# A change to a kernel

A Trainium2 kernel in raw Bass. Each change is traced through the code before it is run; then its result is given, and at the end why.

## The inputs

From the reference program:

~~~python
D_MODEL = 1024
BATCH = 1
SEQ = 1024
DEPTH = 2
DEC_BATCH = 8
DEC_SEQ = 8
PAST_LEN = 8192
PAGE_SIZE = 128
N_MIXERS = 2
N_ATT_LAYERS = (DEPTH + 1) // 2
N_DN_LAYERS = DEPTH // 2
EPS = 1e-6
N_HEADS = 8
HEAD_DIM = D_MODEL // N_HEADS
N_KV_HEADS = 2
GROUP = N_HEADS // N_KV_HEADS
ATT_WIDTH = N_HEADS * HEAD_DIM
IDX_HEADS = 8
IDX_DIM = 64
TOPK_MAX = 256
Q_BLOCK = 128
ATT_SIZES = (ATT_WIDTH, N_KV_HEADS * HEAD_DIM, N_KV_HEADS * HEAD_DIM, IDX_HEADS * IDX_DIM, IDX_DIM, IDX_HEADS, ATT_WIDTH)
ATT_IN = 2 * ATT_WIDTH + 2 * N_KV_HEADS * HEAD_DIM + IDX_HEADS * IDX_DIM + IDX_DIM + IDX_HEADS
DN_HEADS = 8
DN_DK = 128
DN_DV = 128
DN_WIDTH = DN_HEADS * DN_DV
CONV_W = 4
CONV_DIM = 2 * DN_HEADS * DN_DK + DN_WIDTH
CHUNK = 64
DN_IN = CONV_DIM + DN_WIDTH + 2 * DN_HEADS
kernel_name = 'dsa_gated_deltanet_hybrid_step'
_drawn_inputs = setup_inputs
def setup_inputs(seed: int = 0) -> dict:
    key = jax.random.key(seed)
    ks = jax.random.split(key, 24)
    n_pages = PAST_LEN // PAGE_SIZE
    n_pool = (5 * DEC_BATCH * n_pages) // 4
    def nrm(k, shape, scale=1.0):
        return scale * jax.random.normal(k, shape, jnp.float32)
    page_table = jax.random.permutation(ks[7], n_pool)[: DEC_BATCH * n_pages].reshape(DEC_BATCH, n_pages).astype(jnp.int32)
    dt = jnp.exp(jax.random.uniform(ks[20], (N_DN_LAYERS, DN_HEADS), jnp.float32, np.log(1e-3), np.log(1e-1)))
    return {
        'x_prompt': nrm(ks[0], (BATCH, SEQ, D_MODEL)),
        'x_sample': nrm(ks[1], (DEC_BATCH, DEC_SEQ, D_MODEL)),
        'cache_k': nrm(ks[2], (n_pool, PAGE_SIZE, N_ATT_LAYERS, N_KV_HEADS, HEAD_DIM)),
        'cache_v': nrm(ks[3], (n_pool, PAGE_SIZE, N_ATT_LAYERS, N_KV_HEADS, HEAD_DIM)),
        'cache_idx_k': nrm(ks[4], (n_pool, PAGE_SIZE, N_ATT_LAYERS, IDX_DIM)),
        'state_dn_S': nrm(ks[5], (DEC_BATCH, N_DN_LAYERS, DN_HEADS, DN_DK, DN_DV), 0.1),
        'state_dn_conv': nrm(ks[6], (DEC_BATCH, N_DN_LAYERS, CONV_W - 1, CONV_DIM)),
        'page_table': page_table,
        'att_norm': 1.0 + nrm(ks[8], (N_ATT_LAYERS, D_MODEL), 0.05),
        'att_w_in': nrm(ks[9], (N_ATT_LAYERS, D_MODEL, ATT_IN), D_MODEL ** -0.5),
        'att_q_gain': 1.0 + nrm(ks[10], (N_ATT_LAYERS, HEAD_DIM), 0.05),
        'att_k_gain': 1.0 + nrm(ks[11], (N_ATT_LAYERS, HEAD_DIM), 0.05),
        'att_ik_gain': 1.0 + nrm(ks[12], (N_ATT_LAYERS, IDX_DIM), 0.05),
        'att_w_out': nrm(ks[13], (N_ATT_LAYERS, ATT_WIDTH, D_MODEL), ATT_WIDTH ** -0.5),
        'dn_norm': 1.0 + nrm(ks[14], (N_DN_LAYERS, D_MODEL), 0.05),
        'dn_w_in': nrm(ks[15], (N_DN_LAYERS, D_MODEL, DN_IN), D_MODEL ** -0.5),
        'dn_conv_w': nrm(ks[16], (N_DN_LAYERS, CONV_W, CONV_DIM), CONV_W ** -0.5),
        'dn_A_log': jnp.log(jax.random.uniform(ks[17], (N_DN_LAYERS, DN_HEADS), jnp.float32, 1.0, 16.0)),
        'dn_dt_bias': dt + jnp.log(-jnp.expm1(-dt)),
        'dn_o_gain': 1.0 + nrm(ks[18], (N_DN_LAYERS, DN_DV), 0.05),
        'dn_w_out': nrm(ks[19], (N_DN_LAYERS, DN_WIDTH, D_MODEL), DN_WIDTH ** -0.5),
    }
def setup_inputs(seed=0):
    import zlib
    import numpy as np
    out = dict(_drawn_inputs(seed))
    spreads = {}
    factors = {'att_q_gain': 8.0}
    for name, (base, spread) in spreads.items():
        noise = np.random.default_rng([zlib.crc32(name.encode()), seed]).standard_normal(out[name].shape)
        drawn = base * np.exp(spread * noise) if base else spread * noise
        out[name] = __import__('jax').numpy.asarray(drawn.astype(out[name].dtype))
    for name, factor in factors.items():
        out[name] = (out[name] * factor).astype(out[name].dtype)
    return out
~~~

## The kernel

This version passes the check below. Parts that the changes do not touch are left out, as marked.

~~~python
from contextlib import ExitStack
import numpy as np
import concourse.bass as bass
from concourse import mybir
F32 = mybir.dt.float32
I32 = mybir.dt.int32
U32 = mybir.dt.uint32
ALU = mybir.AluOpType
ACT = mybir.ActivationFunctionType
AX = mybir.AxisListType
P = 128
DM = 1024
# ... lines 13 to 22 left out
H, G, HD = 8, 2, 128
GRP = H // G
IH, ID = 8, 64
TOPK = 256
EPS = 1e-6
NB = SEQ // P
# ... lines 29 to 113 left out
def index_project(nc, env):
# ... lines 115 to 118 left out
    with ExitStack() as ctx:
        def sb(name, shape, dt=F32):
            return ctx.enter_context(nc.sbuf_tensor(name, shape, dt))
        def sem(name):
            return new_sem(nc, env, "ix_" + name)
# ... lines 124 to 151 left out
        tpb = ctx.enter_context(nc.psum_tensor("tp_x", [P, 2, 4, P], F32))
        ikp = ctx.enter_context(nc.psum_tensor("ik_ps", [P, 2, 512], F32))
        iqp = ctx.enter_context(nc.psum_tensor("iq_ps", [P, 2, 512], F32))
        ksp = ctx.enter_context(nc.psum_tensor("key_score", [P, 2, 512], F32))
# ... lines 156 to 159 left out
        ssx_ok, rsx_ok, xn_ok, tp_done, tp_evac = (sem(s) for s in ("ssx_ok", "rsx_ok", "xn_ok", "tp_done", "tp_evac"))
# ... lines 161 to 168 left out
        use, uses = {}, 0
# ... lines 170 to 178 left out
        def _(sp):
# ... lines 180 to 199 left out
            for n in range(NT):
                if n + XR < NT:
                    sp.wait_ge(tp_done, use["T", n] + 2)
# ... lines 203 to 248 left out
        def _(pe):
            def transposes_x(n):
                b = use["T", n]
                pe.wait_ge(xn_ok, n + 1)
                for u in range(2):
# ... lines 254 to 258 left out
                    ins.then_inc(tp_done, 1)
# ... lines 260 to 268 left out
            def transpose_ik(n):
# ... lines 270 to 274 left out
                pe.transpose(tpb[:, b % 2, 0, 0:m], ikk[rows(n), n % 2, :, :].rearrange("p a e -> p (a e)"), ident[0:m, 0:m]).then_inc(tp_done, 1)
# ... lines 276 to 315 left out
        def _(act):
# ... lines 317 to 324 left out
            def evac_x(n):
                b = use["T", n]
                m = NS if n == 0 else P
                for u in range(2):
                    act.wait_ge(tp_done, b + u + 1)
                    act.copy(xnT[:, 4 * u:4 * u + 4, cols(n)], tpb[:, (b + u) % 2, :, 0:m]).then_inc(tp_evac, 1)
            def take_keys(n):
# ... lines 332 to 335 left out
                act.copy(ikr[rows(n), n % 2, :], ikp[rows(n), n % 2, 0:ID]).then_inc(ik_taken, 1)
# ... lines 337 to 342 left out
            def evac_ik(n):
                b = use["I", n]
                m = NS if n == 0 else P
                act.wait_ge(tp_done, b + 1)
                act.copy(ikT[0:64, cols(n)], tpb[0:64, b % 2, 0, 0:m])
                act.copy(ikT_odd[64:P, cols(n)], tpb[64:P, b % 2, 0, 0:m]).then_inc(tp_evac, 1)
            def take_queries(r):
                a, e = cols(3 * r).start, cols(3 * r + 2).stop
                for g in range(4):
                    q = 4 * r + g
                    act.wait_ge(iq_done, q + 1)
                    act.copy(iqT[:, g, a:e], iqp[:, q % 2, 0:e - a]).then_inc(iq_ok, 1)
# ... lines 355 to 378 left out
        def _(dve):
# ... lines 380 to 385 left out
            def norm_ik(n):
                dve.wait_ge(rsi_ok, n + 1)
                if n >= 2:
                    dve.wait_ge(ik_out[n % 2], 16 * (n // 2))
                    dve.wait_ge(tp_done, use["I", n - 2] + 1)
# ... lines 391 to 458 left out
def sample_scores(nc, env):
# ... lines 460 to 463 left out
    with ExitStack() as ctx:
        def sb(name, shape, dt=F32):
            return ctx.enter_context(nc.sbuf_tensor(name, shape, dt))
        def sem(name):
            return new_sem(nc, env, name)
# ... lines 469 to 472 left out
        tps = ctx.enter_context(nc.psum_tensor("tps", [P, 2, 4, P], F32))
        sps = ctx.enter_context(nc.psum_tensor("sps", [P, 2, CW], F32))
        rps = ctx.enter_context(nc.psum_tensor("rps", [P, 2, CW], F32))
        mps = ctx.enter_context(nc.psum_tensor("mps", [P, 512], F32))
# ... lines 477 to 546 left out
        def _(act):
            def keys_out(j):
# ... lines 549 to 551 left out
                act.copy(kTs[:, j % 2, :], tps[:, j % 2, :, :].rearrange("p a b -> p (a b)")).then_inc(kT_ok, 1)
# ... lines 553 to 558 left out
            def scores_out(c):
                act.wait_ge(red_done, DB * (c + 1))
                act.copy(in_turn(c), rps[:, c % 2, :].rearrange("p (r j) -> p r j", r=4)).then_inc(sc_ok, 1)
# ... lines 562 to 577 left out
def head_project(nc, env, between):
# ... lines 579 to 581 left out
    with ExitStack() as ctx:
        def sb(name, shape, dt=F32):
            return ctx.enter_context(nc.sbuf_tensor(name, shape, dt))
        def sem(name):
            return new_sem(nc, env, "hp_" + name)
# ... lines 587 to 599 left out
        tpb = ctx.enter_context(nc.psum_tensor("tpb", [P, 2, 4, P], F32))
        acc = ctx.enter_context(nc.psum_tensor("acc", [P, ACC, 512], F32))
        ident, xnT, wa, kT, kTn, v_nat = (keep[k] for k in ("ident", "xnT", "w_kvq", "kT", "kT_new", "v_nat"))
        wa_in, wb_in = env["wa_in"], [sem(f"wb_in{c}") for c in range(3)]
        const_in, gains_ok, pool_chain = sem("const_in"), sem("gains_ok"), sem("pool_chain")
        tp_done, tp_evac, mm_done, raw_ok, ssh_ok, rsh_ok, tanh_ok, acc_rd, nat_ok = (
            sem(s) for s in ("tp_done", "tp_evac", "mm_done", "raw_ok", "ssh_ok", "rsh_ok", "tanh_ok", "acc_rd", "nat_ok"))
# ... lines 607 to 634 left out
        def _(sp):
# ... lines 636 to 638 left out
            def store(n):
# ... lines 640 to 644 left out
                sp.dma_start(d["v_all"][out, :], v_nat[q, n, :]).then_inc(st[par], 16)
# ... lines 646 to 661 left out
        def _(pe):
# ... lines 663 to 676 left out
            def turn(n, u):
# ... lines 678 to 685 left out
                ins.then_inc(tp_done, 1)
# ... lines 687 to 700 left out
        def _(act):
# ... lines 702 to 705 left out
            def take(n, c):
# ... lines 707 to 709 left out
                if c == 0:
                    if n > 1:
                        act.wait_ge(st[par], 16 * NST * (n // 2))
                    act.copy(v_nat[q, n, :], src[:, 256:512])
                    ins = act.copy(raw[q, par, DM:QK], src[:, 0:256])
                else:
                    ins = act.copy(raw[q, par, (c - 1) * 512:c * 512], src)
# ... lines 717 to 735 left out
            def evac(n, u):
# ... lines 737 to 739 left out
                act.wait_ge(tp_done, k + 1)
                src = tpb[:, k % 2, :, q]
                if u < 2:
                    ins = act.copy(qTb[:, 4 * u:4 * u + 4, q], src)
                else:
                    dst = kTn[:] if n == 0 else kT[:, :, (n - 1) * P:n * P]
                    ins = act.copy(dst, src[:, 0:2, :])
                ins.then_inc(tp_evac, 1)
            for c in range(3):
                take(0, c)
                take(1, c)
            squares(0)
            squares(1)
            for c in (3, 4):
                tanh(0, c)
                tanh(1, c)
                evac(0, c - 3)
            evac(0, 2)
            for n in range(2, m):
                for c in range(NC):
                    if c < 3:
                        take(n, c)
                    else:
                        tanh(n, c)
                    if 1 <= c <= 3:
                        evac(n - 1, c - 1)
                    if c == 2:
                        squares(n)
            for u in range(3):
                evac(m - 1, u)
        @block.vector
        def _(dve):
            dve.wait_ge(const_in, 32)
            dve.tensor_scalar(gqs[:], gq[:], HD ** -0.5, None, ALU.mult).then_inc(gains_ok, 1)
            dve.wait_ge(gains_ok, 1)
            topk = prompt_topk(keep, junk, dve, env["topk_chain"]["link"])
            topk(*TOPK_IN["heads"])
            def norms(n):
                q, par = rows(n), n % 2
                dve.wait_ge(rsh_ok, n + 1)
                for h in range(H + G):
                    r = raw[q, par, h * HD:(h + 1) * HD]
                    ins = dve.scalar_tensor_tensor(r, r, rsh[q, par, h:h + 1], (gqs if h < H else gk)[q, :], ALU.mult, ALU.mult)
                ins.then_inc(nat_ok, 1)
            def gate(n, c):
                q = rows(n)
                v = sgate[q, n % 2, (c - 3) * 512:(c - 2) * 512]
                dve.wait_ge(tanh_ok, gate_at[n, c])
                dve.scalar_tensor_tensor(v, v, 1.0, acc[q, at[n, c] % ACC, :], ALU.add, ALU.mult).then_inc(acc_rd, 1)
            norms(0)
            norms(1)
            for c in (3, 4):
                gate(0, c)
                gate(1, c)
            parts, (u0, u1) = 2 * (m - 3), TOPK_IN["heads_late"]
            search = 2 * (u1 - u0)
            def beside(k):
                a, e = ((search + 3 * NX_P) * q // parts for q in (k, k + 1))
                topk(u0 + min(a, search) // 2, u0 + min(e, search) // 2)
                between(dve, max(a - search, 0) // 3, max(e - search, 0) // 3)
            for n in range(2, m):
                k = 2 * (n - 2)
                if n < m - 1:
                    beside(k)
                norms(n)
                if n < m - 1:
                    beside(k + 1)
                gate(n, 3)
                gate(n, 4)
def extraction(env, sem):
    keep = env["keep"]
    scores, top_v, top_i = keep["scores"], keep["top_v"], keep["top_i"]
    state = {}
    def run(dve, first, last):
        link = state.setdefault("link", chain(dve, sem))
        for n in range(first, last):
            r = n // 3
            v = top_v[:, 8 * r:8 * r + 8]
            if n % 3 == 0:
                link(dve.max(v, scores[:]))
            elif n % 3 == 1:
                dve.max_index(top_i[:, 8 * r:8 * r + 8], v, scores[:])
            else:
                link(dve.match_replace(scores[:], v, scores[:], -3e38))
    return run
def prompt_attend(nc, env, between):
    d, keep = env["dram"], env["keep"]
# ... lines 827 to 833 stand in the diff
            return ctx.enter_context(nc.sbuf_tensor(name, shape, dt))
        def sem(name):
            return new_sem(nc, env, name)
        q, gate, x, og = (keep["first_blk"][k] for k in ("q", "gate", "x", "og"))
        lm = sb("lm", [P, LR, SEQ])
        mx = sb("mx_blk", [P, H])
        nmx = sb("nmx_blk", [P, H])
        rs = sb("rs_blk", [P, H])
        ri = sb("ri_blk", [P, H])
        pT = sb("pT_blk", [P, 2, NB, P])
        ogT = sb("ogT_blk", [P, H, P])
        ring = ctx.enter_context(nc.psum_tensor("ring", [P, 2, SEQ], F32))
        tpb = ctx.enter_context(nc.psum_tensor("tp_blk", [P, 2, 4, P], F32))
        ops = ctx.enter_context(nc.psum_tensor("o_blk", [P, 2, 512], F32))
        nxt, ss, rss = keep["dn_ahead"], keep["dn_ss"], keep["dn_rs"]
        mhalf = sb("mhalf_pa", [P, 1])
        x1_in, ss_ok, rs_ok, xn_ok = [env["stores"]["dx_in0"], env["stores"]["dx_in1"]], *(env["stores"][k] for k in ("dss_ok", "drs_ok", "dxn_ok"))
        gx_in = sem("gx_in")
        half_ok = sem("half_pa")
        once = env["stores"]["pa_once"]
        q_in, g_in, xb_in = ([s, sem(t)] for s, t in zip(env["first_blk"], ("q_in1", "g_in1", "xb_in1")))
        ring_done = sem("ring_done")
        lm_ok = sem("lm_ok")
        y_ok = sem("y_ok")
        exp_ok = sem("p_ok")
# ... lines 859 to 864 stand in the diff
        uses = [("l", 0), ("l", 1)]
        turns = []
        for s in range(NH + 1):
            i, h = divmod(s, H)
            if s + 2 < NH:
                uses.append(("l", s + 2))
            if (h == OG_AT and 1 <= i) or s == NH:
                turns.append(("og", i - 1 if s < NH else NB - 1))
            if (h == Y_AT and 1 <= i) or s == NH:
                uses.append(("y", i - 1 if s < NH else NB - 1))
            if s < NH:
                turns.append(("p", s))
        at = {u: n for n, u in enumerate(uses)}
        tp_at, n = {}, 0
        for t in turns:
            tp_at[t] = n
            n += 2 if t[0] == "og" else (t[1] // H + 4) // 4
        def tiles(hc):
            return hc // H + 1
        def turned(t):
            return tp_at[t] + (2 if t[0] == "og" else (tiles(t[1]) + 3) // 4)
        block = ctx.enter_context(nc.Block())
        @block.sync
        def _(sp):
            def rows(i):
                return slice((i + 1) * P, (i + 2) * P)
            def load_q(i):
                sp.dma_start(q[:, i % 2, :, :].rearrange("p a b -> p (a b)"), d["qT_d"][rows(i), :]).then_inc(q_in[i % 2], 16)
            def load_gate(i):
                sp.dma_start(gate[:, i % 2, :], d["gate_d"][rows(i), :]).then_inc(g_in[i % 2], 16)
            def load_x(i):
                sp.dma_start(x[:, i % 2, :], d["x_all"][rows(i), :]).then_inc(xb_in[i % 2], 16)
            load_q(1)
            load_gate(1)
            load_x(1)
            sp.dma_start(wo[:], d["att_w_out"].rearrange("l (h p) n -> p (l h) n", p=P)).then_inc(once, 16)
            for i in range(NB):
                if i + 2 < NB:
                    sp.wait_ge(ring_done, at["l", i * H + H - 1] + 1)
                    load_q(i + 2)
                    sp.wait_ge(og_ok, (i + 1) * H)
                    load_gate(i + 2)
                sp.wait_ge(y_ok, i + 1)
                sp.dma_start(d["y1_d"][(i + 1) * P:(i + 2) * P, :], x[:, i % 2, :]).then_inc(y_out[i % 2], 16)
                if i + 2 < NB:
                    sp.wait_ge(y_out[i % 2], 16 * (i // 2 + 1))
                    load_x(i + 2)
                if i < 2:
                    sp.dma_start(nxt[:, i, :], d["y1_d"][rows(i), :]).then_inc(x1_in[i], 16)
                if i == NORM_AT - 2:
                    sp.wait_ge(ss_ok, 2)
                    sp.dma_start(nxt[:, 2, :], d["dn_norm"][0:1, :].partition_broadcast(P)).then_inc(gx_in, 16)
                    sp.dma_start(keep["w_z0"][:], d["dn_w_in"].rearrange("l (k p) n -> p (l k) n", p=P)[:, :, CONV:CONV + 512]).then_inc(env["stores"]["wz_in0"], 16)
            for u in range(2):
                sp.wait_ge(y_out[u], 16 * (NB // 2))
        @block.gpsimd
        def _(pool):
            pool.memset(mhalf[:], -0.5).then_inc(half_ok, 1)
            pool.wait_ge(half_ok, 1)
            for t in range(2):
                pool.wait_ge(ss_ok, t + 1)
                pool.tensor_scalar(ss[:, t, :], ss[:, t, :], 1.0 / DM, EPS, ALU.mult, ALU.add).then_inc(half_ok, 1)
                pool.wait_ge(half_ok, t + 2)
                pool.tensor_tensor(rss[:, t, :], ss[:, t, :], mhalf[:], ALU.pow).then_inc(rs_ok, 1)
        @block.tensor
        def _(pe):
            def claim(u):
                n = at[u]
                if n >= 2:
                    kind, k = uses[n - 2]
                    pe.wait_ge(lm_ok if kind == "l" else y_ok, k + 1)
                return ring[:, n % 2, :]
            def logits(hc):
                i, h = divmod(hc, H)
                if h == 0:
                    pe.wait_ge(q_in[i % 2], 16 * (i // 2 + 1))
                dst = claim(("l", hc))
                for a in range(0, (i + 1) * P, 512):
                    w = min(512, (i + 1) * P - a)
                    ins = pe.matmul(dst[:, a:a + w], q[:, i % 2, h, :], kT[:, h // GRP, a:a + w], start=True, stop=True)
                ins.then_inc(ring_done, 1)
            def turn(t, src, count):
                for n in range(0, count, 4):
                    b = tp_at[t] + n // 4
                    if b >= 2:
                        pe.wait_ge(tp_evac, b - 1)
                    for k in range(n, min(n + 4, count)):
                        ins = pe.transpose(tpb[:, b % 2, k - n, :], src[:, k * P:(k + 1) * P], ident[:])
                    ins.then_inc(tp_done, 1)
            def turn_probs(hc):
                pe.wait_ge(exp_ok, hc + 1)
                turn(("p", hc), lm[:, hc % LR, :], tiles(hc))
            def weigh(hc):
# ... lines 958 to 964 stand in the diff
                ins.then_inc(o_done, 1)
            def turn_out(i):
                pe.wait_ge(og_ok, (i + 1) * H)
                turn(("og", i), og[:, i % 2, :], H)
            def out_proj(i):
                dst = claim(("y", i))
                pe.wait_ge(tp_evac, turned(("og", i)))
                if i == 0:
                    pe.wait_ge(once, 16)
                for a in range(0, DM, 512):
                    for h in range(H):
                        ins = pe.matmul(dst[:, a:a + 512], ogT[:, h, :], wo[:, h, a:a + 512], start=(h == 0), stop=(h == H - 1))
                ins.then_inc(ring_done, 1)
            logits(0)
            logits(1)
            for hc in range(NH):
                i, h = divmod(hc, H)
                if hc + 2 < NH:
                    logits(hc + 2)
                if i >= 1 and h == OG_AT:
                    turn_out(i - 1)
                if i >= 1 and h == Y_AT:
                    out_proj(i - 1)
                turn_probs(hc)
                if hc >= 1:
                    weigh(hc - 1)
            weigh(NH - 1)
            turn_out(NB - 1)
            out_proj(NB - 1)
        @block.scalar
        def _(act):
            def exps(hc):
                h, w = hc % H, tiles(hc) * P
                act.wait_ge(lm_ok, hc + 1)
                act.activation(lm[:, hc % LR, 0:w], lm[:, hc % LR, 0:w], ACT.Exp, bias=nmx[:, h:h + 1],
                               accum_out=rs[:, h:h + 1]).then_inc(exp_ok, 1)
            def evac(t, count, dst):
                for n in range(0, count, 4):
                    b, m = tp_at[t] + n // 4, min(4, count - n)
                    act.wait_ge(tp_done, b + 1)
                    out, src = dst[:, n:n + m, :].rearrange("p a b -> p (a b)"), tpb[:, b % 2, 0:m, :].rearrange("p a b -> p (a b)")
                    ins = act.mul(out, src, 0.5) if t[0] == "og" else act.copy(out, src)
                    ins.then_inc(tp_evac, 1)
            def out_turned(i):
# ... lines 1009 to 1014 stand in the diff
                if hc + 1 < NH:
                    exps(hc + 1)
                if i == SQUARE_AT and h in (6, 7):
                    t = h - 6
                    act.wait_ge(x1_in[t], 16)
                    if t == 1:
                        act.wait_ge(ss_ok, 1)
                    act.activation(nxt[:, 2, :], nxt[:, t, :], ACT.Square, accum_out=ss[:, t, :]).then_inc(ss_ok, 1)
# ... lines 1023 to 1030 stand in the diff
            link = chain(dve, dv)
            def masked(hc):
                i, h = divmod(hc, H)
                w = tiles(hc) * P
                dve.wait_ge(ring_done, at["l", hc] + 1)
                if hc >= LR:
                    dve.wait_ge(tp_done, turned(("p", hc - LR)))
                link(dve.tensor_tensor_reduce(lm[:, hc % LR, 0:w], ring[:, at["l", hc] % 2, 0:w], key_mask[:, KM[i]:KM[i] + w],
                                              1.0, -3e38, ALU.add, ALU.max, mx[:, h:h + 1]))
                dve.tensor_scalar(nmx[:, h:h + 1], mx[:, h:h + 1], -1.0, None, ALU.mult).then_inc(lm_ok, 1)
            def normed(hc):
# ... lines 1042 to 1053 stand in the diff
                dve.wait_ge(xb_in[i % 2], 16 * (i // 2 + 1))
                dve.wait_ge(ring_done, at["y", i] + 1)
# ... lines 1056 to 1062 stand in the diff
            for hc in range(NH):
                i, h = divmod(hc, H)
                if hc + 2 < NH:
                    masked(hc + 2)
                if i >= 1 and h == RES_AT:
                    residual(i - 1)
                if hc >= 2:
                    normed(hc - 2)
                if i == NORM_AT and h in (6, 7):
                    t = h - 6
                    dve.wait_ge(rs_ok, t + 1)
                    dve.wait_ge(gx_in, 16)
                    dve.scalar_tensor_tensor(nxt[:, t, :], nxt[:, t, :], rss[:, t, :], nxt[:, 2, :], ALU.mult, ALU.mult).then_inc(xn_ok, 1)
                between(dve, NX_P + int((NX_B - NX_P) * ahead / total + 0.5), NX_P + int((NX_B - NX_P) * (ahead + span(hc)) / total + 0.5))
                ahead += span(hc)
            normed(NH - 2)
            normed(NH - 1)
            residual(NB - 1)
class Ring:
    def __init__(self, size, uses):
        self.size, self.uses, self.at, self.turn, seen = size, uses, {}, {}, {}
        for n, (key, reader) in enumerate(uses):
            seen[id(reader)] = seen.get(id(reader), 0) + 1
            self.at[key], self.turn[key] = n, seen[id(reader)]
    def slot(self, key):
        return self.at[key] % self.size
    def claim(self, pe, key):
        n = self.at[key]
        if n >= self.size:
            before, reader = self.uses[n - self.size]
            pe.wait_ge(reader, self.turn[before])
        return n % self.size
    def filled(self, key):
        return self.at[key] + 1
def dn_inputs(nc, env, between):
    d, keep = env["dram"], env["keep"]
    ident, xT = keep["ident"], keep["xT"]
    XR = 3
    CH = [(CONV, 512), (CONV + 512, 512), (CONV + 1024, 16)]
    with ExitStack() as ctx:
        def sb(name, shape, dt=F32):
            return ctx.enter_context(nc.sbuf_tensor(name, shape, dt))
        def sem(name):
            return new_sem(nc, env, name)
        wz_rest = keep["home"][:, 0:KT * 528].rearrange("p (k n) -> p k n", k=KT)
        ahead = keep["dn_ahead"]
        x = [ahead[:, 0, :], ahead[:, 1, :], sb("x_dn", [P, DM])[:]]
        junk = sb("junk_dn", [P, DM])
        gx = ahead[:, 2, :]
        go = sb("gain_o", [P, HD])
        th = sb("tanh_z", [P, 2, DM])
        gz = sb("gz", [P, 2, DM])
        ss, rs = keep["dn_ss"], keep["dn_rs"]
        mhalf = sb("mhalf_dn", [P, 1])
        acc_ch, mm_ch = keep["acc_ch"], env["mm_ch"]
        tpb = acc_ch[:].rearrange("p a (b c) -> p a b c", b=4)
        acc = ctx.enter_context(nc.psum_tensor("acc_dn", [P, 6, 512], F32))
        ba, al, dtb, w_ch, cw_n = (keep[k] for k in ("ba", "a_log", "dt_bias", "w_ch", "conv_w_nat"))
        once = sem("dn_once")
        wz_in = [env["stores"]["wz_in0"], sem("wz_in1"), sem("wz_in2")]
        x_in = [env["stores"]["dx_in0"], env["stores"]["dx_in1"], sem("dx_in2")]
        ss_ok, rs_ok, xn_ok = (env["stores"][k] for k in ("dss_ok", "drs_ok", "dxn_ok"))
        tp_done, tp_evac = sem("dtp_done"), sem("dtp_evac")
        mm_done, th_ok, gz_ok, ba_ok, z_rd = sem("dmm_done"), sem("dth_ok"), sem("dgz_ok"), sem("dba_ok"), sem("dz_rd")
        st = [env["stores"][f"z_out{u}"] for u in range(2)]
        pch = sem("pool_chain_dn")
        w_in, cw_in = env["w_ch_in"], env["cw_in"]
        block = ctx.enter_context(nc.Block())
        @block.sync
        def _(sp):
            def rows(n):
                return slice((n + 1) * P, (n + 2) * P)
            def load(n):
                sp.dma_start(x[n % XR], d["y1_d"][rows(n), :]).then_inc(x_in[n % XR], 16)
            def load_w(c):
                a, w = CH[c]
                sp.dma_start(wz_rest[:, :, a - CONV - 512:a - CONV - 512 + w],
                             d["dn_w_in"].rearrange("l (k p) n -> p (l k) n", p=P)[:, :, a:a + w]).then_inc(wz_in[c], 16)
            load_w(1)
            load(2)
# ... lines 1143 to 1146 left out
            for n in range(NB):
                if n + XR < NB:
                    sp.wait_ge(tp_done, 2 * (n + 1))
# ... lines 1150 to 1178 left out
        def _(pe):
            def turn(n):
                pe.wait_ge(xn_ok, n + 1)
                for u in range(2):
# ... lines 1183 to 1186 left out
                    ins.then_inc(tp_done, 1)
# ... lines 1188 to 1208 left out
        def _(act):
# ... lines 1210 to 1216 left out
            def evac(n):
                for u in range(2):
                    act.wait_ge(tp_done, 2 * n + u + 1)
                    act.copy(xT[:, 4 * u:4 * u + 4, n * P:(n + 1) * P], tpb[:, u, :, :]).then_inc(tp_evac, 1)
            evac(0)
            for n in range(NB):
# ... lines 1223 to 1232 left out
                act.copy(ba[:, n, :], acc[:, 3 * (n % 2) + 2, 0:16]).then_inc(ba_ok, 1)
# ... lines 1234 to 1247 left out
def conv_attend(nc, env, between):
    d, keep = env["dram"], env["keep"]
    ident, xT, kTn, cw, og = (keep[k] for k in ("ident", "xT", "kT_new", "conv_w", "og_s"))
# ... lines 1251 to 1273 left out
    with ExitStack() as ctx:
        def sb(name, shape, dt=F32):
            return ctx.enter_context(nc.sbuf_tensor(name, shape, dt))
        def sem(name):
            return new_sem(nc, env, name)
# ... lines 1279 to 1288 left out
        ri = sb("rev_i", [NS, TOPK])
# ... lines 1290 to 1328 left out
        pT = sb("pT", [P, 2, 3, P])
        acc, mm = keep["acc_ch"], env["mm_ch"]
        tpk = ctx.enter_context(nc.psum_tensor("tpk", [P, 2, 512], F32))
        ltp = ctx.enter_context(nc.psum_tensor("ltp", [P, 512], F32))
        lgt = ctx.enter_context(nc.psum_tensor("lgt", [P, 512], F32))
        op = ctx.enter_context(nc.psum_tensor("op", [P, 2, 512], F32))
# ... lines 1335 to 1394 left out
        def _(pool):
            pool.memset(xp[:], 0.0).then_inc(zero_ok, 1)
            pool.wait_ge(row_ok, 1)
            for j in range(NK + TU + AHEAD):
                if j < NK:
                    t, u = divmod(j, TU)
# ... lines 1401 to 1405 left out
                if v >= 0:
                    t, u = divmod(v, TU)
# ... lines 1408 to 1412 left out
        def _(pe):
# ... lines 1414 to 1439 left out
            def dots(j):
                t, u = divmod(j, TU)
# ... lines 1442 to 1464 left out
            def weigh(v):
                t, u = divmod(v, TU)
                if u == 0:
# ... lines 1468 to 1470 left out
                    pe.matmul(op[:, t % 2, 0:P], vnew[:, t, :], pT[0:32, t % 2, 2, :], start=True, stop=False, skip_group_check=True)
                if u % 8 == 0:
                    pe.wait_ge(v_in[v // 8 % 4], 16 * 8 * (t + 1))
                for g in range(G):
                    a = (u // 2) * H + g * GRP
                    ins = pe.matmul(op[:, t % 2, a:a + GRP], vg[:, v % VR, g * HD:(g + 1) * HD], pT[:, t % 2, u % 2, a:a + GRP],
# ... lines 1477 to 1514 left out
            def sample_out(c):
# ... lines 1516 to 1518 left out
                for h in range(H):
                    ins = pe.matmul(acc[0:NS, c, :], og[:, h, :], wo[c][:, h, :], start=(h == 0), stop=(h == H - 1))
# ... lines 1521 to 1526 left out
        def _(act):
            def take_half(c, s):
# ... lines 1529 to 1533 left out
                act.copy(xp[:, c % 2, 3 + s * 512:3 + (s + 1) * 512], acc[:, s, :]).then_inc(x_ok, 1)
                if s == 1:
                    act.wait_ge(x_ok, 2 * c + 2)
                    act.copy(tail[:, :, c], xp[:, c % 2, SEQ:]).then_inc(tail_ok, 1)
# ... lines 1538 to 1549 left out
            def keys_out(j):
# ... lines 1551 to 1553 left out
                act.copy(ktg[:, j % 2, :, :].rearrange("p a b -> p (a b)"), tpk[:, j % 2, 0:256]).then_inc(kT_ok, 1)
            def unit(j):
# ... lines 1556 to 1559 left out
                for t in range(NQT):
                    b = TU * (t + 1)
                    if j == b - 1:
# ... lines 1563 to 1565 left out
                        act.copy(lt[:].rearrange("p a b -> p (a b)"), ltp[:, 0:256]).then_inc(lt_ok, 1)
# ... lines 1567 to 1584 left out
            act.copy(nb[:], lgt[0:3 * NCH, 0:P]).then_inc(nb_ok, 1)
        @block.vector
        def _(dve):
# ... lines 1588 to 1609 left out
            def merged():
# ... lines 1611 to 1614 left out
                link(dve.tensor_copy(ri[:], idxf[NS:P, ::-1]))
                link(dve.tensor_tensor(take[:], idxf[0:NS, :], ri[:], ALU.is_lt))
# ... lines 1617 to 1620 left out
                link(dve.tensor_tensor(key[:], idxf[0:NS, :], ri[:], ALU.subtract))
                link(dve.tensor_tensor(key[:], key[:], take[:], ALU.mult))
                link(dve.tensor_tensor(key[:], key[:], ri[:], ALU.add))
# ... lines 1624 to 1676 left out
            def copy_probs(t):
# ... lines 1678 to 1680 left out
                dve.tensor_copy(pT[:, t % 2, 0:2, :].rearrange("p a b -> p (a b)"), lgt[:, 0:256])
                dve.tensor_copy(pT[0:32, t % 2, 2, :], lgt[0:32, 256:256 + P]).then_inc(pt_ok, 1)
            def gated(t):
                dve.wait_ge(v_read, TU * (t + 1))
                dve.tensor_tensor(og[:, :, t * QT:(t + 1) * QT], op[:, t % 2, 0:P].rearrange("p (q h) -> p h q", h=H),
# ... lines 1686 to 1735 left out
def dn_sample(nc, env):
# ... lines 1737 to 1745 left out
    with ExitStack() as ctx:
        def sb(name, shape, dt=F32):
            return ctx.enter_context(nc.sbuf_tensor(name, shape, dt))
        def sem(name):
            return new_sem(nc, env, "sm_" + name)
# ... lines 1751 to 1771 left out
        tps = ctx.enter_context(nc.psum_tensor("tp_s", [P, 512], F32))
        bps = ctx.enter_context(nc.psum_tensor("ba_ps", [P, 512], F32))
        acc = ctx.enter_context(nc.psum_tensor("acc_s", [P, 2, 512], F32))
        cbp = ctx.enter_context(nc.psum_tensor("cb_ps", [P, 2, 512], F32))
# ... lines 1776 to 1780 left out
        y_ok, ss_ok, rs_ok, xn_ok, tp_done, xT_ok = (sem(s) for s in ("y_ok", "ss_ok", "rs_ok", "xn_ok", "tp_done", "xT_ok"))
# ... lines 1782 to 1832 left out
        def _(pe):
# ... lines 1834 to 1840 left out
            ins.then_inc(tp_done, 1)
# ... lines 1842 to 1876 left out
        def _(act):
# ... lines 1878 to 1884 left out
            for u in range(2):
                c0, c1 = 16 * u, min(NCH, 16 * u + 16)
                ins = act.copy(xp[:, c0:c1, :, 0:3], cbp[:, u, 0:(c1 - c0) * NB3].rearrange("p (c b i) -> p c b i", b=DB, i=3))
# ... lines 1888 to 1890 left out
            act.wait_ge(tp_done, 1)
            act.copy(xT[:].rearrange("p a b -> p (a b)"), tps[:]).then_inc(xT_ok, 1)
            def row(u):
                act.wait_ge(mm, u + 1)
                act.copy(nat[:, u * 512:(u + 1) * 512], acc[0:NS, u % 2, :]).then_inc(row_ok, 1)
            def columns(n):
                act.wait_ge(tr_done, n + 1)
                act.copy(xp[:, n * CG:(n + 1) * CG, :, 3:], cbp[:, n % 2, :].rearrange("p (c b t) -> p c b t", b=DB, t=DS)).then_inc(x_ok, 1)
# ... lines 1899 to 1912 left out
            act.copy(ba[:], bps[0:NS, 0:16]).then_inc(ba_ok, 1)
# ... lines 1914 to 1974 left out
def dn_scan(nc, env):
# ... lines 1976 to 1979 left out
    with ExitStack() as ctx:
        def sb(name, shape, dt=F32):
            return ctx.enter_context(nc.sbuf_tensor(name, shape, dt))
        def sem(name):
            return new_sem(nc, env, "sc_" + name)
        wo = keep["home"][:].rearrange("p (h n) -> p h n", h=H)
        S = sb("S_p", [P, H, HD])
# ... lines 1987 to 2032 left out
        PA = ctx.enter_context(nc.psum_tensor("PA", [P, 4, 512], F32))
        PB = ctx.enter_context(nc.psum_tensor("PB", [P, 4, 512], F32))
# ... lines 2035 to 2045 left out
        sq_ok, ssr_ok, rso_ok, og_ok, kdm_ok, gsel_ok, s_zero = (
            sem(s) for s in ("sq_ok", "ssr_ok", "rso_ok", "og_ok", "kdm_ok", "gsel_ok", "s_zero"))
# ... lines 2048 to 2108 left out
        def in_turn(norm_in, prep, values, first, level, write, base, read_state, solve, update, norm, gated, turned, output):
# ... lines 2110 to 2116 left out
            for n in range(NT):
# ... lines 2118 to 2139 left out
                turned(n)
# ... lines 2141 to 2155 left out
        def _(sp):
# ... lines 2157 to 2177 left out
            for n in range(NT):
# ... lines 2179 to 2193 left out
                if n + 2 < NT:
                    sp.wait_ge(og_ok, n + 1)
# ... lines 2196 to 2205 left out
        def _(pe):
# ... lines 2207 to 2354 left out
            def turned(n):
                for r in range(2):
                    rb.claim(pe, ("oT", n, r))
                    pe.wait_ge(og_ok, n + 1)
                    for h in range(HG):
                        ins = pe.transpose(b4(("oT", n, r))[:, h, :], o[:, HG * r + h, :], ident[:])
                    ins.then_inc(fb, 1)
# ... lines 2362 to 2369 left out
            in_turn(norm_in, prep, values, first, level, nothing, nothing, read_state, solve, update, nothing, nothing, turned, output)
        @block.scalar
        def _(act):
            def norm_in(n):
# ... lines 2374 to 2378 left out
                for what in ("kt", "qt"):
                    for r in range(2):
                        act.wait_ge(fa, ra.filled((what, n, r)))
                        v = PA[:, ra.slot((what, n, r)), :]
                        if what == "kt":
                            act.copy(kd[:, p, hs(r), :], a4((what, n, r))).then_inc(kraw_ok, 1)
# ... lines 2385 to 2416 left out
            def level(n, l):
                for r in range(2):
                    act.wait_ge(fa, ra.filled(("Y", n, l, r)))
                    if by_blocks(n, l):
                        act.copy(Y[0:64, hs(r), 64:], a4(("Y", n, l, r))[0:64, :, 64:]).then_inc(a_act, 1)
                    else:
                        act.copy(Y[:, hs(r), :], a4(("Y", n, l, r))).then_inc(a_act, 1)
# ... lines 2424 to 2438 left out
            def solve(n):
                for r in range(2):
                    act.wait_ge(fb, rb.filled(("u", n, r)))
                    act.copy(u[:, hs(r), :], b4(("u", n, r))).then_inc(b_act, 1)
# ... lines 2443 to 2453 left out
            def turned(n):
                for r in range(2):
                    act.wait_ge(fb, rb.filled(("oT", n, r)))
                    act.copy(ogT[:, hs(r), :], b4(("oT", n, r))).then_inc(b_act, 1)
            in_turn(norm_in, prep, values, nothing, level, write, nothing, read_state, solve, update, nothing, nothing, turned, nothing)
        @block.gpsimd
        def _(pool):
# ... lines 2461 to 2464 left out
            def norms(n):
                p = n % 2
                pool.wait_ge(a_dve, ra.turn["qt", n, 1])
                if n >= 2:
                    pool.wait_ge(og_ok, n - 1)
# ... lines 2470 to 2519 left out
        def _(dve):
# ... lines 2521 to 2644 left out
            def gated(n):
# ... lines 2646 to 2653 left out
                ins.then_inc(og_ok, 1)
# ... lines 2655 to 2697 left out
def build(nc, d):
    with ExitStack() as ctx:
# ... lines 2700 to 2713 left out
        with ExitStack() as att:
            for name, shape, dt in (("kT", [P, G, SEQ], F32), ("v_nat", [P, NT, G * HD], F32),
# ... lines 2716 to 2722 left out
            with ExitStack() as index:
# ... lines 2724 to 2728 left out
                keep["w_kvq"] = early.enter_context(nc.sbuf_tensor("w_kvq", [P, KT, 1024], F32, side="right"))
# ... lines 2730 to 2733 left out
            for k, name in enumerate(("gate", "x", "og")):
# ... lines 2735 to 2748 left out
        keep["acc_ch"] = ch_psum.enter_context(nc.psum_tensor("acc_ch", [P, 2, 512], F32))
# ... lines 2750 to 2775 left out
    ins = {k: v for k, v in a.items() if k not in ("x_sample", "x_prompt")}
# ... lines 2777 to 2798 left out
~~~

## The check

Each version is built for the chip and then run in the instruction-level simulator with its race detector on. The run must end, and the outputs must be finite and agree with the reference within bounds. A version can fail by a data race, a semaphore race, a deadlock, NaN or inf, wrong values, a read of memory that it has not written, or a refusal by the build. The simulator fills memory that was never written with NaN and refuses most reads of bytes that still belong to an earlier tile.

## Change 1, to the kernel above

~~~diff
--- before.py
+++ after.py
@@ -827,7 +827,7 @@
     ident, kT, v_nat, key_mask, wo = (keep[k] for k in ("ident", "kT", "v_nat", "key_mask", "wo"))
     NH = NB * H
     LR = 3
-    OG_AT, Y_AT, RES_AT = 2, 3, 4
+    OG_AT, Y_AT, RES_AT = 3, 4, 5
     SQUARE_AT, NORM_AT = 3, 6
     with ExitStack() as ctx:
         def sb(name, shape, dt=F32):
@@ -859,6 +859,7 @@
         tp_done = sem("tpb_done")
         tp_evac = sem("tpb_evac")
         o_done = sem("ob_done")
+        o_taken = sem("ob_taken")
         og_ok = sem("og_ok")
         y_out = [env["stores"][f"y1_out{u}"] for u in range(2)]
         dv = sem("dve_chain_pa")
@@ -958,7 +959,7 @@
                 g = hc % H // GRP
                 pe.wait_ge(tp_evac, turned(("p", hc)))
                 if hc >= 2:
-                    pe.wait_ge(og_ok, hc - 1)
+                    pe.wait_ge(o_taken, hc - 1)
                 for k in range(tiles(hc)):
                     ins = pe.matmul(ops[:, hc % 2, 0:HD], pT[:, hc % 2, k, :], v_nat[:, k + 1, g * HD:(g + 1) * HD],
                                     start=(k == 0), stop=(k == tiles(hc) - 1))
@@ -1009,6 +1010,12 @@
                 if i >= 1:
                     act.wait_ge(ring_done, at["y", i - 1] + 1)
                 evac(("og", i), H, ogT)
+            def take_out(hc):
+                i, h = divmod(hc, H)
+                act.wait_ge(o_done, hc + 1)
+                if i >= 2 and h == 0:
+                    act.wait_ge(tp_done, turned(("og", i - 2)))
+                act.copy(og[:, i % 2, h * HD:(h + 1) * HD], ops[:, hc % 2, 0:HD]).then_inc(o_taken, 1)
             exps(0)
             for hc in range(NH):
                 i, h = divmod(hc, H)
@@ -1023,8 +1030,10 @@
                 if i >= 1 and h == OG_AT:
                     out_turned(i - 1)
                 if hc >= 2:
-                    act.wait_ge(o_done, hc - 1)
+                    take_out(hc - 2)
                 evac(("p", hc), tiles(hc), pT[:, hc % 2, :, :])
+            take_out(NH - 2)
+            take_out(NH - 1)
             out_turned(NB - 1)
         @block.vector
         def _(dve):
@@ -1042,12 +1051,10 @@
                 i, h = divmod(hc, H)
                 if h == 0:
                     dve.wait_ge(g_in[i % 2], 16 * (i // 2 + 1))
-                    if i >= 2:
-                        dve.wait_ge(tp_done, turned(("og", i - 2)))
                 dve.wait_ge(exp_ok, hc + 1)
                 link(dve.reciprocal(ri[:, h:h + 1], rs[:, h:h + 1]))
-                dve.wait_ge(o_done, hc + 1)
-                dve.scalar_tensor_tensor(og[:, i % 2, h * HD:(h + 1) * HD], ops[:, hc % 2, 0:HD], ri[:, h:h + 1],
+                dve.wait_ge(o_taken, hc + 1)
+                dve.scalar_tensor_tensor(og[:, i % 2, h * HD:(h + 1) * HD], og[:, i % 2, h * HD:(h + 1) * HD], ri[:, h:h + 1],
                                          gate[:, i % 2, h * HD:(h + 1) * HD], ALU.mult, ALU.mult).then_inc(og_ok, 1)
             def residual(i):
                 xv = x[:, i % 2, :]
@@ -1056,7 +1063,7 @@
                 dve.tensor_tensor(xv, xv, ring[:, at["y", i] % 2, :], ALU.add).then_inc(y_ok, 1)
             def span(hc):
                 i, h = divmod(hc, H)
-                return 0.55 * (i + 1) + (14.0 if i >= 1 and h == Y_AT else 0.0)
+                return (0.55 * (i + 1) if i >= 3 else 0.0) + (24.75 if i >= 1 and h == Y_AT else 0.0)
             total, ahead = sum(span(hc) for hc in range(NH)), 0.0
             masked(0)
             masked(1)
~~~

### Trace

1. The hunks in order.
 - a: `OG_AT, Y_AT, RES_AT` go from 2, 3, 4 to 3, 4, 5. This moves entries in `uses` and `turns`, hence the slots of `ring` and `tpb`.
 - b: new semaphore `o_taken`.
 - c: `weigh` waits on `o_taken` instead of `og_ok` before it reuses an `ops` bank.
 - d: new `take_out(hc)` on ScalarE copies `ops[:, hc % 2, 0:HD]` into `og`.
 - e: the ScalarE loop calls `take_out(hc - 2)` where it waited on `o_done`; two calls follow the loop.
 - f: `normed` loses its `tp_done` and `o_done` waits, waits on `o_taken`, and works on `og` in place.
 - g: `span` gets new weights, so `between` gets different ranges.

2. Hunk a, static order. The lists are built from the same constants. At s = 8i+3, `turns` gets ("og", i-1) and then ("p", s); PE calls `turn_out(i - 1)` and then `turn_probs(hc)`, and ScalarE calls `out_turned` and then `evac(("p", hc)...)`. At s = 8i+4, `uses` gets l(s+2) and then y(i-1); PE calls `logits(hc + 2)` and then `out_proj(i - 1)`. The three orders agree.

3. Hunk a, can `ring` deadlock? Take i = 1: y(0) is claimed at PE trip 12, two uses after l(13), so it needs `lm_ok` 14, which is masked(13), at DVE trip 11. At PE trip 13, l(15) follows l(14) by two uses: `lm_ok` 15, masked(14), DVE trip 12. At PE trip 14, l(16) follows y(0): `y_ok` 1, from `residual(0)` at DVE trip 13 (8+5). That trip first runs masked(15), which needs l(15) from PE trip 13, and then y(0) from PE trip 12. Every wait points to earlier work.

4. Hunk a, other users. `SQUARE_AT` work sits at trips 30 and 31 and needs `x1_in`; rows 1 are stored after residual(1) at trip 21. `gx_in` is loaded in sync iteration 4, after `y_ok` 5 (residual(4), trip 45), and is used at trip 54. Both come in time.

5. Hunk c, the `ops` banks. `ops` is [P, 2, 512] fp32, one 2 KiB bank per slot. weigh(2) writes bank 0 after `o_taken` 1, that is, after take_out(0) has finished reading it. weigh(63) needs 62, meaning take_out(61), which reads bank 1. Does any other engine still read `ops`? The only other reader was `normed`, and its operand is now `og`. TensorE and ScalarE are ordered both ways on each bank, by `o_done` and `o_taken`, which is what the Trainium skill's PSUM page asks for: a guard by bank. PSUM size does not change: ring 4 + tpb 2 + ops 2 = 8 banks.

6. Hunk e removes `act.wait_ge(o_done, hc - 1)`. That wait protected `pT[:, hc % 2]` from being overwritten while weigh(hc-2) read it. `take_out(hc - 2)` contains `act.wait_ge(o_done, hc + 1)` with its argument hc-2, so the value is again hc-1, and it precedes the `evac`. Nothing is lost for trips 2 to 63.

7. Hunk d, the write into `og`. Slot i % 2 was last read by `turn_out(i - 2)`. For i ≥ 2 and h = 0 the copy waits `tp_done` for turned(("og", i - 2)). Example: take_out(16) runs at ScalarE trip 18, and turn_out(0) was at PE trip 11. The later heads 17 to 23 follow that wait on the same ScalarE stream. DVE's earlier writes to the slot are ordered as well, since turn_out(0) waited `og_ok` 8. Blocks 0 and 1 are the first uses of their slots.

8. Hunk f removes two waits. `tp_done`: does DVE now write `og` too early? Its write follows `o_taken` hc+1, and that copy followed the `tp_done` wait. DVE also passed `turned(("p", hc - LR))` in `masked`, a later position of `tp_done`. `o_done`: DVE no longer touches `ops`. The wait goes with the read.

9. Hunk f, in place. `scalar_tensor_tensor` reads and writes exactly the same 128 columns, elementwise, with [P,1] `ri` and `gate`, all in fp32 SBUF over all 128 partitions. The same op in place appears in `norms` as `r, r, rsh...`. The copy in `take_out` reads fp32 PSUM and writes SBUF on ScalarE, which is legal. The product ops·ri·gate is the same value as before, and the sums of at most 1024 exponentials no greater than 1 times v stay finite.

10. `rs` and `ri` after the change. exps(hc+1) overwrites `rs[:, (hc+1) % 8]`, last read by the reciprocal in normed(hc-7). exps waits `lm_ok` hc+2 from masked(hc+1), which DVE issues at trip hc-1, after normed(hc-4) and thus well after that reciprocal, which goes through `link`. The removed waits played no part in this.

11. A cycle through the new edge? At trip hc DVE waits for take_out(hc-2), ScalarE trip hc. ScalarE reaches it after exps(hc+1), which needs masked(hc+1), DVE trip hc-1. take_out needs weigh(hc-2), PE trip hc-1, which needs evac of p(hc-2), ScalarE trip hc-2, and take_out(hc-4), same trip. At h = 3, for i = 1: ScalarE trip 11 first waits for turn_out(0), PE trip 11. That needs `og_ok` 8, normed(7), DVE trip 9, and so take_out(7), ScalarE trip 9. No cycle appears.

12. The tail. weigh(63) needs `o_taken` 62 and the evac of p(63), both in ScalarE trip 63. Then take_out(62) and take_out(63) run, normed(62) and normed(63) follow, `og_ok` reaches 64, turn_out(7) runs, and ScalarE's `out_turned(7)` comes after both copies. Had it come before them the kernel would hang; it does not. `o_taken` ends at 64 with ScalarE as its only incrementer.

13. Hunk g. Each end is computed from `ahead + span(hc)` and the next start from the updated `ahead`, the same sum, so ranges are contiguous. Zero spans give empty ranges. The last end rounds to NX_B. The extraction steps keep their order and merely move between trips; `normed` and `residual` share no buffer with `scores`, `top_v` or `top_i`.

14. Hunk b. One more semaphore; the total and `new_sem` lie in left-out lines, so no finding rests on them.

15. Weighing. No fault was found. The riskiest new access is ScalarE's write into `og` while an older block may still be transposed; `act.wait_ge(tp_done, turned(("og", i - 2)))` closes it, and `dve.wait_ge(o_taken, hc + 1)` carries the order on to DVE. The forecast is that the version passes, with the unseen semaphore count as the main residue of doubt.

Verdict before the run: it passes the check (chance of passing: 91 in 100).

### Result

The version passed the check. It also gave the right result on a Trainium2 chip.

## Why change 1 passed

A near version failed with a data race:

~~~text
PsumBankConflict: PSUM bank conflict (core 0): DVE READ(o_blk) and the earlier PE WRITE(o_blk) both use PSUM bank 6, partitions 0-31, and nothing orders them: the earlier instruction is PE instruction #1193 and engine DVE is only synchronized with PE instructions through #1188.
Prior Instruction I-4789 :  PE Matmult wait:S[tpb_evac]>=3 out=[dt.float32@o_blk_set+256:[[1024, 128], [1, 128]]] in=[dt.float32@v_nat_set+256:[[2304, 128], [1, 128]], dt.float32@pT_blk_set:[[2048, 128], [1, 128]]] start_tensor_calc=True stop_tensor_calc=True tile_size=(128, 128) tile_position=(0, 0)  update:S[ob_done]++1
[cut]
~~~

From that version to this one (the hunks that bear on the fault; 3 others are left out):

~~~diff
--- before.py
+++ after.py
@@ -829,5 +829,4 @@
     LR = 3
     OG_AT, Y_AT, RES_AT = 3, 4, 5
-    OR = 4
     SQUARE_AT, NORM_AT = 3, 6
     with ExitStack() as ctx:
@@ -883,6 +883,4 @@
         def tiles(hc):
             return hc // H + 1
-        def head_out(hc):
-            return o_blk[:, hc % 2, hc // 2 % 2 * 256:hc // 2 % 2 * 256 + HD]
         def turned(t):
             return tp_at[t] + (2 if t[0] == "og" else (tiles(t[1]) + 3) // 4)
@@ -961,8 +959,8 @@
                 g = hc % H // GRP
                 pe.wait_ge(tp_evac, turned(("p", hc)))
-                if hc >= OR:
-                    pe.wait_ge(og_ok, hc - OR + 1)
+                if hc >= 2:
+                    pe.wait_ge(o_taken, hc - 1)
                 for k in range(tiles(hc)):
-                    ins = pe.matmul(head_out(hc), pT[:, hc % 2, k, :], v_nat[:, k + 1, g * HD:(g + 1) * HD],
+                    ins = pe.matmul(ops[:, hc % 2, 0:HD], pT[:, hc % 2, k, :], v_nat[:, k + 1, g * HD:(g + 1) * HD],
                                     start=(k == 0), stop=(k == tiles(hc) - 1))
                 ins.then_inc(o_done, 1)
@@ -1013,4 +1011,10 @@
                     act.wait_ge(ring_done, at["y", i - 1] + 1)
                 evac(("og", i), H, ogT)
+            def take_out(hc):
+                i, h = divmod(hc, H)
+                act.wait_ge(o_done, hc + 1)
+                if i >= 2 and h == 0:
+                    act.wait_ge(tp_done, turned(("og", i - 2)))
+                act.copy(og[:, i % 2, h * HD:(h + 1) * HD], ops[:, hc % 2, 0:HD]).then_inc(o_taken, 1)
             exps(0)
             for hc in range(NH):
@@ -1027,6 +1031,8 @@
                     out_turned(i - 1)
                 if hc >= 2:
-                    act.wait_ge(o_done, hc - 1)
+                    take_out(hc - 2)
                 evac(("p", hc), tiles(hc), pT[:, hc % 2, :, :])
+            take_out(NH - 2)
+            take_out(NH - 1)
             out_turned(NB - 1)
         @block.vector
@@ -1046,10 +1052,8 @@
                 if h == 0:
                     dve.wait_ge(g_in[i % 2], 16 * (i // 2 + 1))
-                    if i >= 2:
-                        dve.wait_ge(tp_done, turned(("og", i - 2)))
                 dve.wait_ge(exp_ok, hc + 1)
                 link(dve.reciprocal(ri[:, h:h + 1], rs[:, h:h + 1]))
-                dve.wait_ge(o_done, hc + 1)
-                dve.scalar_tensor_tensor(og[:, i % 2, h * HD:(h + 1) * HD], head_out(hc), ri[:, h:h + 1],
+                dve.wait_ge(o_taken, hc + 1)
+                dve.scalar_tensor_tensor(og[:, i % 2, h * HD:(h + 1) * HD], og[:, i % 2, h * HD:(h + 1) * HD], ri[:, h:h + 1],
                                          gate[:, i % 2, h * HD:(h + 1) * HD], ALU.mult, ALU.mult).then_inc(og_ok, 1)
             def residual(i):
~~~

`ops` keeps one 2 KiB bank per slot, and TensorE and the draining engine share it, so the change could most easily have broken there.

`weigh(hc)` is held by `pe.wait_ge(o_taken, hc - 1)`, met only when `take_out(hc - 2)` has read that bank. In the other direction `act.wait_ge(o_done, hc + 1)` holds the copy. In `normed`, DVE now reads `og`, not `ops`.

The near version's `head_out` put two heads in each bank and let `weigh` run `OR = 4` heads ahead, with no reuse wait before head 4. The printed matmul writes `o_blk_set+256` after `S[tpb_evac]>=3`. That is `weigh(2)`: slot 0, second half, and `turned(("p", 2))` is 3. DVE was ordered only through PE #1188, not #1193, and read the same bank, likely `head_out(0)` in `normed(0)`.

The columns are disjoint, yet the message counts by bank. The Trainium skill's PSUM page states the same rule: a different address in one bank and quadrant still collides. The kernel before the change was protected by `pe.wait_ge(og_ok, hc - 1)` with one head per bank.

`take_out` also covers the old protection of `pT`: with argument `hc - 2` its wait is again `o_done` `hc - 1`, ahead of the `evac`. The `tp_done` wait for `og` moved into it.

The trace in hindsight. Step 5 decided it, by guarding `ops` by bank in both directions; steps 6 to 8 account for the moved waits, and step 12 for the tail. Step 11 is false in "ScalarE trip 11 first waits for turn_out(0)": `exps(hc + 1)` comes earlier in that trip, so its first wait is `lm_ok` 13, from masked(12) at DVE trip 10. The absence of a cycle stands. Step 14 left the semaphore total open; the pass settles it. Step 13 rested partly on unprinted lines for what `between` runs; the pass settles that too. The other recounted numbers hold.

To carry over. When a PSUM drain moves to another engine or a bank gets more slots, check that the matmul's reuse wait covers every earlier read of that bank, not only of the same columns. Where a wait is removed, find the new line that still protects each buffer it covered, as `take_out` does here for `pT` and `og`.
